# A change to a kernel

A Trainium2 kernel in raw Bass. Each change is traced through the code before it is run; then its result is given, and at the end why.

## The inputs

From the reference program:

~~~python
D_MODEL = 1024
BATCH = 1
SEQ = 256
DEPTH = 2
N_MEM = 256
EPS = 1e-6
ROPE_THETA = 10000.0
ATT_HEADS = 8
ATT_KV_HEADS = 2
ATT_HEAD_DIM = D_MODEL // ATT_HEADS
IDX_HEADS = 4
IDX_DIM = 64
TOPK_MAX = 256
Q_BLOCK = 128
GDN_HEADS = 8
GDN_DK = 128
GDN_DV = 128
CONV_K = 4
CHUNK = 64
XATT_HEADS = 4
XATT_HEAD_DIM = D_MODEL // XATT_HEADS
FF_DIM = -(-8 * D_MODEL // (3 * 256)) * 256
A_Q = ATT_HEADS * ATT_HEAD_DIM
A_KV = ATT_KV_HEADS * ATT_HEAD_DIM
I_Q = IDX_HEADS * IDX_DIM
I_K = IDX_DIM
I_W = IDX_HEADS
B_QK = GDN_HEADS * GDN_DK
B_V = GDN_HEADS * GDN_DV
B_QKV = 2 * B_QK + B_V
B_A = GDN_HEADS
B_B = GDN_HEADS
G_A = A_Q
G_B = B_V
IN_SPLITS = (A_Q, A_KV, A_KV, I_Q, I_K, I_W, B_QKV, B_A, B_B, G_A, G_B)
IN_COLS = A_Q + 2 * A_KV + I_Q + I_K + I_W + B_QKV + B_A + B_B + G_A + G_B
kernel_name = "hybrid_dsa_gdn_parallel_block"
_drawn_inputs = setup_inputs
def setup_inputs(seed: int = 0) -> dict:
    key = jax.random.key(seed)
    ks = jax.random.split(key, 24)
    f32 = jnp.float32
    def dense(k, shape, fan_in):
        return jax.random.normal(k, shape, f32) * (fan_in ** -0.5)
    def gain(k):
        return 1.0 + 0.02 * jax.random.normal(k, (DEPTH, D_MODEL), f32)
    x = jax.random.normal(ks[0], (BATCH, SEQ, D_MODEL), f32)
    mem = jax.random.normal(ks[1], (BATCH, N_MEM, D_MODEL), f32)
    offsets = jax.random.randint(ks[2], (BATCH, 1), 0, 1024, dtype=jnp.int32)
    positions = offsets + jnp.arange(SEQ, dtype=jnp.int32)[None, :]
    dt = jnp.exp(jax.random.uniform(ks[6], (DEPTH, GDN_HEADS), f32,
                                    jnp.log(0.001), jnp.log(0.1)))
    return {
        "x": x,
        "mem": mem,
        "positions": positions,
        "norm_mix_pre": gain(ks[3]),
        "w_in": dense(ks[4], (DEPTH, D_MODEL, IN_COLS), D_MODEL),
        "conv_w": 0.5 * jax.random.normal(ks[5], (DEPTH, CONV_K, B_QKV), f32),
        "a_log": jnp.log(jax.random.uniform(ks[7], (DEPTH, GDN_HEADS), f32, 1.0, 16.0)),
        "dt_bias": dt + jnp.log(-jnp.expm1(-dt)),
        "gdn_norm": 1.0 + 0.02 * jax.random.normal(ks[8], (DEPTH, GDN_DV), f32),
        "w_out": dense(ks[9], (DEPTH, A_Q, D_MODEL), A_Q),
        "norm_mix_post": gain(ks[10]),
        "norm_x_pre": gain(ks[11]),
        "norm_mem": gain(ks[12]),
        "w_xq": dense(ks[13], (DEPTH, D_MODEL, D_MODEL), D_MODEL),
        "w_xkv": dense(ks[14], (DEPTH, D_MODEL, 2 * D_MODEL), D_MODEL),
        "w_xo": dense(ks[15], (DEPTH, D_MODEL, D_MODEL), D_MODEL),
        "norm_x_post": gain(ks[16]),
        "norm_ffn_pre": gain(ks[17]),
        "w_gu": dense(ks[18], (DEPTH, D_MODEL, 2 * FF_DIM), D_MODEL),
        "w_down": dense(ks[19], (DEPTH, FF_DIM, D_MODEL), FF_DIM),
        "norm_ffn_post": gain(ks[20]),
    }
def setup_inputs(seed=0):
    import zlib
    import numpy as np
    out = dict(_drawn_inputs(seed))
    spreads = {}
    factors = {'norm_x_pre': 3.009, 'norm_x_post': 2.948, 'norm_ffn_post': 3.622}
    for name, (base, spread) in spreads.items():
        noise = np.random.default_rng([zlib.crc32(name.encode()), seed]).standard_normal(out[name].shape)
        drawn = base * np.exp(spread * noise) if base else spread * noise
        out[name] = __import__('jax').numpy.asarray(drawn.astype(out[name].dtype))
    for name, factor in factors.items():
        out[name] = (out[name] * factor).astype(out[name].dtype)
    return out
~~~

## The kernel

This version passes the check below. Parts that the changes do not touch are left out, as marked.

~~~python
from contextlib import ExitStack
import numpy as np
import concourse.bass as bass
from concourse import mybir
ALU = mybir.AluOpType
ACT = mybir.ActivationFunctionType
AX_X = mybir.AxisListType.X
F32 = mybir.dt.float32
F32R = mybir.dt.float32r
BF16 = mybir.dt.bfloat16
I32 = mybir.dt.int32
P = 128
D = 1024
KT = D // P
S = 256
TILES = S // P
DEPTH = 2
EPS = 1e-6
THETA = 10000.0
HEADS, KV_HEADS, DH = 8, 2, 128
# ... lines 21 to 23 left out
G_HEADS = 8
# ... lines 25 to 30 left out
SIZES = dict(q=HEADS * DH, k=KV_HEADS * DH, v=KV_HEADS * DH, iq=IDX_HEADS * IDX_DIM, ik=IDX_DIM, iw=IDX_HEADS,
             bq=D, bk=D, bv=D, ba=G_HEADS, bb=G_HEADS, ga=D, gb=D)
COL = dict(zip(SIZES, np.cumsum([0] + list(SIZES.values())[:-1]).tolist()))
# ... lines 34 to 39 stand in the diff
    first, more = layer == 0, layer + 1 < DEPTH
    return (
        (both("xk", 0, 1) + [("xk", 2, 0)] if first else both("xk", 1, 2))
        + both("iq", 0) + [("small", 0, 0)] + both("k", 0) + both("v", 0) + both("q", *range(4))
        + both("bk", *range(4)) + both("bq", *range(4)) + both("bv", *range(4)) + both("ga", *range(4)) + both("gb", *range(4))
# ... lines 45 to 54 left out
RAWS, HIGHS = 5, 4
# ... lines 56 to 63 left out
BLOCK = 32
BLOCKS = P // BLOCK
# ... lines 66 to 90 left out
        self.after = {}
        self.layer = 0
# ... lines 93 to 99 left out
    def at(self, layer, what):
        return self.sem, self.plan.marks.get((self.name, layer, what), 1)
def program(nc, plan, x_in, mem_in, pos_in, weights, params, pre_gains, post_gains, consts, consts_b, m_dram, t_dram, out):
    with ExitStack() as ctx:
# ... lines 104 to 141 left out
        conv_t = sb("conv", 3 * D * TILES)
        mem_low_t = sb("mem_low", D * TILES, F32R)
        th_t = sb("th", 1024)
# ... lines 145 to 155 left out
        selb_t = sb("sel_bias", TILES * S, BF16, conv_t, 2 * D * TILES)
        pre_gain_t = sb("pre_gain", D, F32, gates_t, 3 * D)
        mem_high_t = sb("mem_high", D * TILES, F32R, conv_t, 2 * D * TILES)
        after_t = sb("after", P, F32R)
# ... lines 160 to 186 left out
        after = const_t[:, C_AFTER:C_AFTER + P]
# ... lines 188 to 192 left out
        ident_b = constb_t[:, 0:P]
        decay_bias = constb_t[:, P:5 * P]
        gates = gates_t[:, :].rearrange("p (k t) -> p k t", t=S)
        conv = conv_t[:, :].rearrange("p (k t) -> p k t", t=S)
        th = th_t[:, :].rearrange("p (b n) -> p b n", b=2)
# ... lines 198 to 227 left out
        q_sums = sq_t[:, 512:512 + S]
# ... lines 229 to 234 left out
        kT = kd_t[:, :].rearrange("p (g t) -> p g t", g=KV_HEADS)
        v_tok = v_t[:, :].rearrange("p (c d) -> p c d", c=TILES)
        sel_bias = selb_t[:, :].rearrange("p (c s) -> p c s", c=TILES)
# ... lines 238 to 259 left out
        e_last, e_cum = tiny(8), tiny(8)
        ss_kq = tiny(32).rearrange("p (c b) -> p c b", c=TILES)
        rk, v_scale, d_k, m_scale, o_eps, k_scale0 = two(), two(), two(), two(), two(), tiny(8)
# ... lines 263 to 283 left out
        pe_gdn = steps("pe_gdn")
# ... lines 285 to 290 left out
        act_att = steps("act_att")
        act_gdn = steps("act_gdn")
# ... lines 293 to 297 left out
        dve_conv = steps("dve_conv")
        dve_att = steps("dve_att")
        dve_gdn = steps("dve_gdn")
# ... lines 301 to 311 left out
        def bank(what):
            return psum[:, plan.banks.get((plan.layer, what), 0), :]
        angles = y_t[:, 2 * S:6 * S].rearrange("p (w t) -> p w t", w=4)
        def tap(k, block):
# ... lines 316 to 326 left out
        def heads(ap, m):
            return ap.unsqueeze(1).broadcast_to([P, m, ap.shape[-1]])
# ... lines 329 to 375 left out
        def ahead(what, extra):
            return plan.after.get((plan.layer, what), 0) + extra
# ... lines 378 to 399 left out
        def _(pe):
# ... lines 401 to 410 left out
            for layer in range(DEPTH):
# ... lines 412 to 418 left out
                def claim(what, reader, banks=range(7), turns=True):
                    b = min(banks, key=lambda b: ((b - turn[0]) % 8))
                    if turns:
                        turn[0] = (b + 1) % 8
                    if b in last:
                        pe.wait_ge(*last[b][0].at(layer, last[b][1]))
                    last[b] = reader
                    plan.banks[layer, what] = b
                    return psum[:, b, :]
# ... lines 428 to 445 left out
                def wide(key, act, reader, banks=range(7), waits={}):
                    o = claim(key, reader, banks)
                    for b in range(2):
                        mm = wide_half(o[:, b * S:(b + 1) * S], HALF_AT[(layer,) + key + (b,)], act, {} if b else waits)
                        mm.then_inc(slots.sem, mark(slots, key if b else (key, "first")))
# ... lines 451 to 535 left out
                wide(("iq", 0), h, (dve_rope, "iq"), (4,), waits={4: dve_part.at(layer, ("h_low", "mix", 1, 1))})
# ... lines 537 to 545 left out
                for b in range(2):
                    w = weights_here(HALF_AT[layer, "v", 0, b])
                    for c in range(TILES):
                        for k4 in range(4):
                            k = 4 * b + k4
                            mm = product(o[:, c * 256:(c + 1) * 256], pick(h, lambda t: t[:, k, c * P:(c + 1) * P]),
                                         pick(w, lambda t: t[:, k4 * 256:(k4 + 1) * 256]), k == 0 and c == 0, k == KT - 1 and c == 1,
                                         skip_group_check=True)
# ... lines 554 to 557 left out
                for c in range(TILES):
                    keys = (c + 1) * P
# ... lines 560 to 575 left out
                def gram(kind, g, other, banks):
# ... lines 577 to 583 left out
                    mm.then_inc(pe_gdn.sem, mark(pe_gdn, what))
                pe.wait_ge(masks_loaded, 32)
                pe.wait_ge(after_ready, 1)
                for c in range(TILES):
                    pe.wait_ge(*dve_gate.at(layer, ("g_upto", c, 1)))
                    for hh in range(2):
                        what = ("decay", c, hh)
                        o = claim(what, (act_gdn, what))
                        for part in range(2):
                            mm = pe.matmul(o, after_t[:, :], g_upto[part][:, c, 4 * hh:4 * hh + 4, :], start=(part == 0), stop=(part == 1))
                        mm.then_inc(pe_gdn.sem, mark(pe_gdn, what))
                pe.matmul(misc[:, 32:40], after, g_tok[:, 0, :], start=True, stop=True)
                pe.matmul(misc[:, 40:48], upto, g_tok[:, 1, :], start=True, stop=True)\
                    .then_inc(pe_gdn.sem, mark(pe_gdn, "g_sums"))
                def squares():
                    pe.wait_ge(*act_conv.at(layer, ("sq", 7)))
                    o = claim("squares", (act_gdn, "q_sums"), (1,), False)
                    for r in range(2):
                        for n in range(BLOCKS):
# ... lines 603 to 614 stand in the diff
                    keys, n_h = (c + 1) * P, 4 // (c + 1)
# ... lines 616 to 631 stand in the diff
                        o = claim(what, (act_att, what), (j,))
                        pe.wait_ge(*act_att.at(layer, ("p", 0, j // 2)))
                        pe.wait_ge(*act_att.at(layer, ("p", 1, j)))
# ... lines 635 to 638 left out
                def second_half_transposes():
                    for j in range(HEADS // 4):
                        what = ("pt1", j)
                        o = claim(what, (act_att, what), (5 + j,), False)
                        for i in range(4):
# ... lines 644 to 650 stand in the diff
                        pe.wait_ge(*dve_conv.at(layer, ("silu", 3)))
                        for g in (2 * i, 2 * i + 1):
                            gram("kk", g, 0, ((0, 1, 5, 6)[g],))
                squares()
                second_half_transposes()
                turn[0] = 3
                hold("t_block", (5, 6), (act_gdn, "t_block"))
# ... lines 658 to 666 stand in the diff
                    pe.wait_ge(*act_copy.at(layer, "v"))
                    for j in range(HEADS // 2):
                        what = ("att", j)
                        grp_kv = 2 * j // (HEADS // KV_HEADS)
                        o = claim(what, (dve_att, what), beside)
                        pe.matmul(o, v_tok[:, 0, grp_kv * DH:(grp_kv + 1) * DH], pt0[:, 2 * j:2 * j + 2, :],
                                  start=True, stop=False, skip_group_check=True)
                        o2 = o.rearrange("p (h t) -> p h t", h=2)
                        mm = pe.matmul(o2[:, :, P:S], v_tok[:, 1, grp_kv * DH:(grp_kv + 1) * DH], pt1[:, 2 * j:2 * j + 2, :],
                                       start=False, stop=True, skip_group_check=True)
                        mm.then_inc(pe_att.sem, mark(pe_att, what))
                for g in range(4):
# ... lines 679 to 684 left out
                    if g == 0:
                        pe.wait_ge(*dve_conv.at(layer, ("silu", 11)))
                    for i in range(4):
                        tr = pe.transpose(o[:, i * P:(i + 1) * P], conv[:, 16 + 4 * hh + i, c * P:(c + 1) * P], ident)
                    tr.then_inc(pe_gdn.sem, mark(pe_gdn, what))
                for hh in range(2):
# ... lines 691 to 694 left out
                    tr.then_inc(pe_gdn.sem, mark(pe_gdn, what))
                pe.wait_ge(low_loaded, 16 * BLOCKS * (layer + 1))
                steps_done, memory_at = [0], [None, None]
                memory_keys = ([("xk", 2, 1)] if layer == 0 else []) + both("xk", 3)
                def memory_steps(n):
                    for s in range(steps_done[0], steps_done[0] + n):
                        half, k = divmod(s, KT)
                        key = memory_keys[half]
# ... lines 703 to 713 left out
                        if k == KT - 1:
                            mm.then_inc(slots.sem, mark(slots, {("xk", 3, 0): (("xk", 3), "first"), ("xk", 3, 1): ("xk", 3)}.get(key, key)))
                    steps_done[0] += n
                narrow = (0, 1, 4, 5, 6)
                def by_pair(what, reader, act):
# ... lines 719 to 723 left out
                    last_one.then_inc(pe_gdn.sem, mark(pe_gdn, what))
# ... lines 725 to 731 left out
                pe.wait_ge(up_loaded, 16 * BLOCKS * (layer + 1))
# ... lines 733 to 737 left out
                for hf in range(2):
                    pe.wait_ge(*dve_gdn.at(layer, ("t_low", 32, hf)))
                    for p in range(2):
# ... lines 741 to 746 left out
                        tr.then_inc(pe_gdn.sem, mark(pe_gdn, what))
                    for g in (2 * hf, 2 * hf + 1):
# ... lines 749 to 752 left out
                        mm.then_inc(pe_gdn.sem, mark(pe_gdn, what))
                    memory_steps(2)
                for g in range(4):
# ... lines 756 to 758 left out
                    pe.wait_ge(*act_gdn.at(layer, ("t_up", 32, g // 2, 1)))
                    for i in range(4):
                        mm = pe.matmul(o[64:P, i * 64:(i + 1) * 64], t_up[64:P, g, i, 64:P], prod[64:P, g, i, :], start=True, stop=True)
                    mm.then_inc(pe_gdn.sem, mark(pe_gdn, what))
                memory_steps(2)
                for g in range(4):
# ... lines 765 to 769 left out
                    tr.then_inc(pe_gdn.sem, mark(pe_gdn, what))
                memory_steps(2)
                def solve(g):
                    what = ("solved", g)
                    o = claim(what, (dve_gdn, ("v_new", g)), range(3))
                    pe.wait_ge(*act_gdn.at(layer, ("t_up", 64, g)))
# ... lines 776 to 778 left out
                    mm.then_inc(pe_gdn.sem, mark(pe_gdn, what))
                def read_out(g):
# ... lines 781 to 784 left out
                    mm.then_inc(pe_gdn.sem, mark(pe_gdn, what))
                for g in range(2):
                    solve(g)
                for g in range(2):
# ... lines 789 to 794 left out
                    mm.then_inc(pe_gdn.sem, mark(pe_gdn, what))
                for g in range(2):
                    what = ("ks", g)
                    o = claim(what, (dve_gdn, what), range(3))
                    pe.wait_ge(*act_gdn.at(layer, ("state", g)))
# ... lines 800 to 802 left out
                    mm.then_inc(pe_gdn.sem, mark(pe_gdn, what))
                for g in range(2):
                    read_out(g)
                for g in range(2):
# ... lines 807 to 811 left out
                    mm.then_inc(pe_gdn.sem, mark(pe_gdn, what))
# ... lines 813 to 824 left out
                for j in range(G_HEADS // 2):
# ... lines 826 to 834 left out
                    tr.then_inc(pe_gdn.sem, mark(pe_gdn, what))
# ... lines 836 to 953 left out
                def first_slot():
# ... lines 955 to 965 left out
                    def four(key, c, b, of_h, of_w):
                        for k4 in range(4):
                            k = 4 * b + k4
                            mm = pe.matmul(gate_up[key][:, c * 256:(c + 1) * 256], h[of_h][:, k, c * P:(c + 1) * P],
                                           w[key, b][of_w][:, k4 * 256:(k4 + 1) * 256],
                                           start=(c, b, of_h, of_w, k4) == (0, 0, 0, 0, 0), stop=(c, b, of_h, of_w, k4) == (1, 1, 1, 0, 3),
                                           skip_group_check=True)
# ... lines 973 to 1058 left out
        def _(act):
            act.dma_start(const_t[:, 0:N_FIRST], consts[:, 0:N_FIRST]).then_inc(consts_loaded, 16)
            act.dma_start(param_t[:, :], params[0]).then_inc(param_loaded, 16)
            for c in range(TILES):
                act.wait_ge(mem_loaded[c], 16)
                nc.scalar.activation(xn[:, c, :], mem_block(kx_t)[:, c, :], ACT.Square, scale=D ** -0.5, accum_out=ss[:, c:c + 1]).then_inc(mem_act, 1)
# ... lines 1065 to 1080 left out
            for layer in range(DEPTH):
                plan.layer = layer
                high_parts = lambda upto: highs(act, done, upto + HIGHS - 3)
# ... lines 1084 to 1177 left out
                def copy(out, src, producer, what, done, name, extra=3, **kw):
                    high_parts(ahead(what, extra))
                    act.wait_ge(*producer.at(layer, what))
                    nc.scalar.activation(out, src, ACT.Copy, **kw).then_inc(done.sem, done.mark(name))
# ... lines 1182 to 1185 left out
                if layer == 0:
                    highs(act, done, HIGHS)
                    for j in range(4):
                        act.wait_ge(mem_low_ready, 2 * j + 2)
                        nc.scalar.activation(flat(mem_feat[:, 2 * j:2 * j + 2, :]), psum[:, 4 + j, :], ACT.Copy).then_inc(mem_act, 1)
# ... lines 1191 to 1215 left out
                nc.scalar.activation(beta, small[:, :, 12:20], ACT.Tanh, scale=0.5).then_inc(act_gdn.sem, act_gdn.mark("beta"))
                nc.scalar.activation(a_exp, param_t[:, R_ALOG:R_ALOG + 8], ACT.Exp).then_inc(act_gdn.sem, act_gdn.mark("a"))
                act.wait_ge(*dve_gate.at(layer, "abs"))
                nc.scalar.activation(ga_e, ga_abs, ACT.Exp, scale=-1.0).then_inc(act_gdn.sem, act_gdn.mark("e"))
                act.wait_ge(*dve_gate.at(layer, "w"))
                nc.scalar.activation(ga_ln, ga_w, ACT.Ln).then_inc(act_gdn.sem, act_gdn.mark("ln"))
                copy(flat(v_tok), bank(("v", 0)), slots, ("v", 0), act_copy, "v", scale=0.5)
                for c in range(TILES):
                    keys = (c + 1) * P
                    if c == 1:
                        act.wait_ge(*dve_idx.at(layer, ("score", 0)))
                    for odd in range(2):
# ... lines 1228 to 1230 left out
                        nc.scalar.activation(idx_relu[:, odd:odd + 3:2, 0:keys],
                                             bank(what)[:, 0:2 * keys].rearrange("p (h s) -> p h s", h=2), ACT.Relu)\
                            .then_inc(act_att.sem, act_att.mark(what))
                for c in range(TILES):
                    for hh in range(2):
                        what = ("decay", c, hh)
                        high_parts(ahead(what, 3))
                        act.wait_ge(*pe_gdn.at(layer, what))
                        nc.scalar.activation(flat(decay[:, 2 * c + hh, :, :]), bank(what), ACT.Exp).then_inc(act_gdn.sem, act_gdn.mark(what))
                act.wait_ge(*pe_gdn.at(layer, "g_sums"))
                nc.scalar.activation(e_last, psum[:, 7, 32:40], ACT.Exp).then_inc(act_gdn.sem, act_gdn.mark("e_last"))
# ... lines 1242 to 1257 stand in the diff
                    nc.scalar.activation(flat(q_squares[:, 2 * j - 8:2 * j - 6, :]), flat(conv[:, 2 * j:2 * j + 2, :]), ACT.Square)\
                        .then_inc(act_conv.sem, act_conv.mark(("sq", j)))
# ... lines 1260 to 1271 stand in the diff
                        high_parts(ahead(("scores", c, j), 3))
                        act.wait_ge(*dve_att.at(layer, ("max", c, j)))
                        for i in range(n_h):
                            hd = n_h * j + i
                            ins = nc.scalar.activation((p0, p1)[c][:, hd, :], bank(("scores", c, j))[:, i * keys:(i + 1) * keys], ACT.Exp,
                                                       bias=nmx[:, c, hd:hd + 1], scale=DH ** -0.5, accum_out=psumr[:, c, hd:hd + 1])
                        ins.then_inc(act_att.sem, act_att.mark(("scores", c, j)))
                def normalise(c, j):
                    n_h = 4 // (c + 1)
                    act.wait_ge(*dve_att.at(layer, ("inv", c, j)))
                    for hd in range(n_h * j, n_h * (j + 1)):
                        pr = (p0, p1)[c][:, hd, :]
                        ins = nc.scalar.activation(pr, pr, ACT.Copy, scale=pinv[:, c, hd:hd + 1])
                    ins.then_inc(act_att.sem, act_att.mark(("p", c, j)))
                conv_step(4)
                conv_step(5)
                normalise(0, 0)
                conv_step(6)
                normalise(0, 1)
                conv_step(7)
                normalise(1, 0)
                normalise(1, 1)
                conv_step(8)
# ... lines 1295 to 1312 stand in the diff
                def gate(part, i, block0):
                    high_parts(ahead((part, i), 3))
# ... lines 1315 to 1322 stand in the diff
                    gate("gb", i, 8)
                    if i == 0:
                        act.wait_ge(*dve_gdn.at(layer, "t_block"))
                        nc.scalar.activation(t_block_low, t_psum.rearrange("p j i -> p i j"), ACT.Copy).then_inc(act_gdn.sem, act_gdn.mark("t_block_low"))
                        high_parts(ahead(("gb", 1), 1))
                        act.wait_ge(*act_gdn.at(layer, "t_block_low"))
                        act.dma_start(t_dram[SOLVERS:2 * SOLVERS, :], sq_t[SOLVERS:2 * SOLVERS, :]).then_inc(low_stored, 16)
                        nc.scalar.activation(t_block, t_psum, ACT.Copy).then_inc(act_gdn.sem, act_gdn.mark("t_block"))
                        act.wait_ge(*act_gdn.at(layer, "t_block"))
                        act.dma_start(t_dram[0:SOLVERS, :], sq_t[0:SOLVERS, :]).then_inc(up_stored, 16)
                    if i == 1:
                        act.wait_ge(low_stored, 16 * (layer + 1))
                        act.wait_ge(zeros_ready, 2 * (layer + 1))
                        for b in range(BLOCKS):
                            act.dma_start(blocks_of(rb_t, b), blocks_in(t_dram, BLOCKS + b)).then_inc(low_loaded, 16)
# ... lines 1338 to 1341 left out
                    if i >= 2:
                        act.wait_ge(*pe_gdn.at(layer, ("v_tok", i)))
# ... lines 1344 to 1360 left out
                for g in range(4):
# ... lines 1362 to 1365 left out
                    else:
                        act.wait_ge(*pe_gdn.at(layer, ("o", g)))
                        act.wait_ge(*dve_gdn.at(layer, ("rhs", 2 + g)))
                    nc.scalar.activation(th[:, g % 2, :], bank(("o", g)), ACT.Square).then_inc(act_gdn.sem, act_gdn.mark(("o_sq", g)))
# ... lines 1370 to 1426 left out
                for i in range(FF_SLOTS):
                    high_parts(ahead(("gate", i), 1 if i == 0 and layer + 1 == DEPTH else 3))
                    act.wait_ge(*(dve_ff.at(layer, ("sum", "gate", i)) if in_pairs(i) else slots.at(layer, ("gate", i))))
                    if i >= 2:
                        act.wait_ge(*dve_ff.at(layer, ("silu", i - 2)))
                    nc.scalar.activation(tanh_of(i), slot_of("gate", i), ACT.Tanh, scale=0.5).then_inc(act_ff.sem, act_ff.mark(("tanh", i)))
# ... lines 1433 to 1447 left out
        def _(pool):
            pool.wait_ge(consts_loaded, 16)
            for c in range(TILES):
                pool.wait_ge(mem_act, c + 1)
                nc.gpsimd.tensor_tensor(rs[:, c:c + 1], ss[:, c:c + 1], eps_col, ALU.add).then_inc(mem_pool, 1)
# ... lines 1453 to 1458 left out
            for layer in range(DEPTH):
                plan.layer = layer
                def rsqrt(sums, r, ready, what, name, more=eps_col):
                    pool.wait_ge(*ready.at(layer, what))
                    nc.gpsimd.tensor_tensor(r, sums, more, ALU.add).then_inc(pool_norm.sem, pool_norm.mark(("mean", name)))
                    pool.wait_ge(*pool_norm.at(layer, ("mean", name)))
                    nc.gpsimd.tensor_tensor(r, r, neghalf[:, 0:1], ALU.pow).then_inc(pool_norm.sem, pool_norm.mark(name))
                def prenorm(which, more=None, tiles=range(TILES)):
                    for c in tiles:
# ... lines 1468 to 1470 left out
                        nc.gpsimd.tensor_tensor(more_x[:, c:c + 1], ss_a[:, c:c + 1], eps_col, ALU.add).then_inc(pool_norm.sem, pool_norm.mark(("half_x", which, c)))
# ... lines 1472 to 1494 left out
                for c in range(TILES):
                    for hh in range(2):
                        low_parts(ahead(("decay", c, hh), 3))
                        pool.wait_ge(*act_gdn.at(layer, ("decay", c, hh)))
# ... lines 1499 to 1509 left out
                pool.wait_ge(*pe_att.at(layer, ("att", HEADS // 2 - 1)))
# ... lines 1511 to 1535 left out
        def _(dve):
# ... lines 1537 to 1585 left out
            for layer in range(DEPTH):
                plan.layer = layer
                def link(ins, done, name):
                    ins.then_inc(done.sem, done.mark(name))
                    dve.wait_ge(*done.at(layer, name))
# ... lines 1591 to 1663 left out
                def rotate(what, key, out, blocks, cos, half, name, buf):
# ... lines 1665 to 1667 left out
                    dve.wait_ge(*slots.at(layer, key))
# ... lines 1669 to 1676 left out
                def rotate_ik():
# ... lines 1678 to 1687 left out
                    V.tensor_tensor(ik[64:P], src, tmp, ALU.add).then_inc(dve_rope.sem, dve_rope.mark("ik_upper"))
# ... lines 1689 to 1702 left out
                dve.wait_ge(*act_gdn.at(layer, "e"))
# ... lines 1704 to 1707 left out
                dve.wait_ge(*act_gdn.at(layer, "ln"))
# ... lines 1709 to 1723 left out
                for c in range(TILES):
# ... lines 1725 to 1727 left out
                    keys = (c + 1) * P
                    val = idx_val[:, c, 0:keys]
# ... lines 1730 to 1732 left out
                    acc = bank(("logits", c, 1))[:, 0:keys]
                    acc_diag = acc[:, c * P:(c + 1) * P]
                    link(V.tensor_scalar(acc, idx_relu[:, 0, 0:keys], small[:, c, 0:1], None, ALU.mult), dve_idx, ("w0", c))
                    link(V.tensor_tensor(acc_diag, acc_diag, idx_bias, ALU.add), dve_idx, ("future", c))
                    for hd in range(1, IDX_HEADS):
                        link(V.scalar_tensor_tensor(out=val if hd == 3 else acc, in0=idx_relu[:, hd, 0:keys], scalar=small[:, c, hd:hd + 1], in1=acc,
# ... lines 1739 to 1748 stand in the diff
                        dve.drain()
                        V.max(top8, val)
                        dve.drain()
# ... lines 1752 to 1755 left out
                    if c == 1:
                        dve.wait_ge(*act_gdn.at(layer, "e_cum"))
                        V.tensor_scalar(sel_bias[:, c, 0:P], val[:, 0:P], TAKEN / 2, NEG, ALU.is_gt, ALU.mult)
                    link(V.tensor_scalar(picked, val[:, diag], TAKEN / 2, NEG, ALU.is_gt, ALU.mult), dve_idx, ("sel", c))
                    link(V.tensor_tensor(sel_bias[:, c, diag], picked, idx_bias, ALU.min), dve_idx, ("bias", c))
                def conv_taps(j):
                    low_parts(ahead(CONV_SLOTS[j], 2))
                    for d in range(1, CONV_K):
                        for b in range(2):
                            blk = 2 * j + b
                            if d == 1:
                                dve.wait_ge(*act_conv.at(layer, ("conv", j, 1)))
                            else:
                                dve.wait_ge(*dve_conv.at(layer, ("tap" if b else "tap_a", 4 - d, j)))
                            V.scalar_tensor_tensor(out=conv[:, blk, d:S], in0=bank(CONV_SLOTS[j])[:, b * S:(b + 1) * S - d],
                                                   scalar=tap(3 - d, blk), in1=conv[:, blk, d:S], op0=ALU.mult, op1=ALU.add)\
                                .then_inc(dve_conv.sem, dve_conv.mark(("tap" if b else "tap_a", 3 - d, j)))
# ... lines 1773 to 1784 stand in the diff
                    V.tensor_scalar(nmx[:, c, h0:h0 + n_h], mx[:, c, h0:h0 + n_h], -scale, None, ALU.mult)\
                        .then_inc(dve_att.sem, dve_att.mark(name))
                for j in range(4):
                    conv_step(j)
                for c in range(TILES):
                    keys, n_h = (c + 1) * P, 4 // (c + 1)
                    for j in range(HEADS // n_h):
# ... lines 1792 to 1797 stand in the diff
                        h0, n_h = 4 // (c + 1) * j, 4 // (c + 1)
                        dve.wait_ge(*act_att.at(layer, ("scores", c, j)))
                        V.reciprocal(pinv[:, c, h0:h0 + n_h], psumr[:, c, h0:h0 + n_h]).then_inc(dve_att.sem, dve_att.mark(("inv", c, j)))
                conv_step(5)
                conv_step(6)
                conv_step(7)
                def key_norms(c):
                    for hh in range(2):
                        g = 2 * c + hh
                        low_parts(ahead(("kk", g), 2))
                        dve.wait_ge(*pe_gdn.at(layer, ("kk", g)))
                        link(V.tensor_tensor(own, bank(("kk", g)).rearrange("p (h n) -> p h n", h=4), heads(ident, 4), ALU.mult), dve_gdn, ("own", g))
                        link(V.tensor_reduce(ss_kq[:, c, 4 * hh:4 * hh + 4], own, AX_X, ALU.add), dve_gdn, ("own_sum", g))
                    link(V.tensor_scalar(ss_kq[:, c, 0:8], ss_kq[:, c, 0:8], 4 * EPS, None, ALU.add), dve_gdn, ("ss_k", c))
                    link(V.reciprocal(rk_squared[:, c, :], ss_kq[:, c, 0:8]), dve_gdn, ("rk_squared", c))
                    link(V.tensor_tensor(m_scale[:, c, :], beta[:, c, :], rk_squared[:, c, :], ALU.mult), dve_gdn, ("m_scale", c))
                def gram(kind, g, dst, scale):
# ... lines 1815 to 1817 left out
                    dve.wait_ge(*pe_gdn.at(layer, (kind, g)))
                    for i in range(4):
                        ins = V.scalar_tensor_tensor(out=dst[:, g, i, :], in0=bank((kind, g))[:, i * P:(i + 1) * P],
                                                     scalar=scale[:, c, 4 * hh + i:4 * hh + i + 1], in1=decay[:, g, i, :],
                                                     op0=ALU.mult, op1=ALU.mult)
# ... lines 1823 to 1832 stand in the diff
                link(V.tensor_copy(rk_psum, rk), dve_gdn, "rk_psum")
                V.scalar_tensor_tensor(out=v_scale, in0=ss_kq[:, :, 0:8], scalar=0.5, in1=rk_psum, op0=ALU.mult, op1=ALU.mult)\
# ... lines 1835 to 1842 stand in the diff
                        rest = t_psum[:, 0:n, k + 1:BLOCK]
                        tmp = t_tmp[:, 0:n * m].rearrange("p (c i) -> p c i", c=n)
                        link(V.tensor_tensor(tmp, t_psum[:, 0:n, k:k + 1].broadcast_to([SOLVERS, n, m]),
                                             m_block[:, k:k + 1, k + 1:BLOCK].broadcast_to([SOLVERS, n, m]), ALU.mult), dve_gdn, ("outer", k))
                        ins = V.tensor_tensor(rest, rest, tmp, ALU.subtract)
                        link(ins, dve_gdn, "t_block" if k == BLOCK - 2 else ("rest", k))
# ... lines 1849 to 1854 stand in the diff
                        link(V.tensor_scalar(t_psum, m_block, -1.0, None, ALU.mult), dve_gdn, "t_start")
                        link(V.memset(t_diagonal, 1.0), dve_gdn, "t_diagonal")
# ... lines 1857 to 1860 left out
                for j in range(HEADS // 2):
# ... lines 1862 to 1865 left out
                    V.scalar_tensor_tensor(out=flat(y[:, 2 * j:2 * j + 2, :]), in0=flat(gates[:, 2 * j:2 * j + 2, :]), scalar=1.0,
                                           in1=bank(("att", j)), op0=ALU.add, op1=ALU.mult).then_inc(dve_att.sem, dve_att.mark(("att", j)))
                def by_head(out, what, scale, name):
                    low_parts(ahead(what, 2))
                    dve.wait_ge(*pe_gdn.at(layer, what))
# ... lines 1871 to 1877 left out
                for hf in range(2):
                    low_parts(ahead(("mt", 32, hf), 2))
                    dve.wait_ge(*pe_gdn.at(layer, ("mt", 32, hf)))
# ... lines 1881 to 1884 left out
                for hf in range(2):
                    low_parts(ahead(("tmt", 32, hf), 2))
                    dve.wait_ge(*pe_gdn.at(layer, ("tmt", 32, hf)))
# ... lines 1888 to 1891 left out
                for g in range(4):
                    dve.wait_ge(*pe_gdn.at(layer, ("mt", 64, g)))
                    V.tensor_copy(prod[64:P, g, :, :], bank(("mt", 64, g))[64:P, 0:256].rearrange("p (h n) -> p h n", h=4))\
                        .then_inc(dve_gdn.sem, dve_gdn.mark(("mt", 64, g)))
                for g in range(4):
                    dve.wait_ge(*pe_gdn.at(layer, ("tmt", 64, g)))
                    t = t_low[64:P, g, :, 0:64]
                    V.tensor_tensor(t, t, bank(("tmt", 64, g))[64:P, 0:256].rearrange("p (h n) -> p h n", h=4), ALU.subtract)\
# ... lines 1900 to 1907 stand in the diff
                    dve.wait_ge(*act_gdn.at(layer, ("o_sq", g)))
                    link(V.tensor_reduce(oss[:, c, s4], th[:, g % 2, :].rearrange("p (h n) -> p h n", h=4), AX_X, ALU.add), dve_gdn, ("oss", g))
                    V.scalar_tensor_tensor(out=oscale[:, c, s4], in0=oss[:, c, s4], scalar=1.0 / DH, in1=o_eps[:, c, s4],
                                           op0=ALU.mult, op1=ALU.add).then_inc(dve_gdn.sem, dve_gdn.mark(("o_mean", g)))
                for g in range(2):
                    pred = th[:, g, :].rearrange("p (h n) -> p h n", h=4)
                    by_head(pred, ("ks", g), e_cum[:, 4 * g:4 * g + 4], ("ks", g))
# ... lines 1915 to 1917 left out
                for g in range(2):
                    by_head(sq[:, g, :].rearrange("p (h n) -> p h n", h=4), ("qs", g), e_cum[:, 4 * g:4 * g + 4], ("qs", g))
# ... lines 1920 to 1927 left out
                for g in (2, 3):
                    dve.wait_ge(*pe_gdn.at(layer, ("o", g)))
# ... lines 1930 to 1936 left out
                def y_low(j):
                    dve.wait_ge(*act_part.at(layer, ("y", j)))
                    V.tensor_tensor(flat(y_parts[1][:, 2 * j:2 * j + 2, :]), bank(("yb", j)),
                                    flat(y_parts[0][:, 2 * j:2 * j + 2, :]).bitcast(F32), ALU.subtract).then_inc(dve_part.sem, dve_part.mark(("y_low", j)))
                for j in range(G_HEADS // 2):
                    low_parts(ahead(("yb", j), 2))
                    dve.wait_ge(*pe_gdn.at(layer, ("yb", j)))
# ... lines 1944 to 2021 left out
                for i in range(FF_SLOTS):
# ... lines 2023 to 2025 left out
                    if paired:
                        dve.wait_ge(*slots.at(layer, ("gate", i)))
                        V.tensor_reduce(ff_sum["gate"], ff_pair("gate"), AX_X, ALU.add).then_inc(dve_ff.sem, dve_ff.mark(("sum", "gate", i)))
# ... lines 2029 to 2046 left out
CONV_SLOTS = [(part, i) for part in ("bk", "bq", "bv") for i in range(4)]
# ... lines 2048 to 2050 left out
def flat(ap):
    return ap.rearrange("p a b -> p (a b)")
# ... lines 2053 to 2075 left out
    for layer in range(DEPTH):
# ... lines 2077 to 2083 left out
        for n, (at, name, i, b) in enumerate(ORDER):
# ... lines 2085 to 2104 left out
    for layer in range(DEPTH):
# ... lines 2106 to 2114 left out
    for layer in range(DEPTH):
# ... lines 2116 to 2137 left out
~~~

## The check

Each version is built for the chip and then run in the instruction-level simulator with its race detector on. The run must end, and the outputs must be finite and agree with the reference within bounds. A version can fail by a data race, a semaphore race, a deadlock, NaN or inf, wrong values, a read of memory that it has not written, or a refusal by the build. The simulator fills memory that was never written with NaN and refuses most reads of bytes that still belong to an earlier tile.

## Change 1, to the kernel above

~~~diff
--- before.py
+++ after.py
@@ -34,6 +34,7 @@
 HALF = KT * P
 FF_SLOTS = FF // 256
 FF_PAIR = {"gate": 2, "up": 0}
+TANH_SOONER = (3, 9, 10, 11)
 TOKENWISE = IDX_HEADS + 2 * G_HEADS
 both = lambda part, *which: [(part, i, b) for i in which for b in range(2)]
 def stream_of(layer):
@@ -603,12 +604,15 @@
                             mm = pe.matmul(o[n * BLOCK:(n + 1) * BLOCK, 0:S], pick_row(r), q_squares[:, 4 * r + n, :], start=(r == 0), stop=(r == 1))
                     mm.then_inc(pe_gdn.sem, mark(pe_gdn, "squares"))
                 def square_sums():
-                    o = claim("ss_q", (act_gdn, "ss_q"), (1,), False)
+                    o = claim("ss_q", (dve_gdn, "o_eps"), (2,), False)
+                    pe.wait_ge(*act_gdn.at(layer, "q_sums"))
                     for c in range(TILES):
                         tr = pe.transpose(o[:, c * P:(c + 1) * P], q_sums[:, c * P:(c + 1) * P], ident)
                     tr.then_inc(pe_gdn.sem, mark(pe_gdn, "ss_q"))
                 for i in range(4):
-                    wide(("bk", i), h, (dve_conv, ("tap", 0, i)))
+                    wide(("bk", i), h, (dve_conv, ("silu", i)))
+                pe.wait_ge(*act_gdn.at(layer, "e_cum"))
+                wide(("bq", 0), h, (dve_conv, ("silu", 4)))
                 for c in range(TILES):
                     pe.wait_ge(*dve_idx.at(layer, ("bias", c)))
                     pe.wait_ge(*dve_rope.at(layer, ("q", 3)))
@@ -616,16 +620,15 @@
                     for j in range(HEADS // n_h):
                         what = ("scores", c, j)
                         o = claim(what, (act_att, what))
+                        pe.matmul(o.rearrange("p (h s) -> p h s", h=n_h), ident_b, heads(sel_bias[:, c, 0:keys], n_h),
+                                  start=True, stop=False, skip_group_check=True)
                         for i in range(n_h):
                             hd = n_h * j + i
-                            pe.matmul(o[:, i * keys:(i + 1) * keys], q[:, hd, c * P:(c + 1) * P],
-                                      kT[:, hd // (HEADS // KV_HEADS), 0:keys], start=True, stop=False, skip_group_check=True)
-                            mm = pe.matmul(o[:, i * keys:(i + 1) * keys], ident_b, sel_bias[:, c, 0:keys],
-                                           start=False, stop=True, skip_group_check=True)
+                            mm = pe.matmul(o[:, i * keys:(i + 1) * keys], q[:, hd, c * P:(c + 1) * P],
+                                           kT[:, hd // (HEADS // KV_HEADS), 0:keys], start=False, stop=True, skip_group_check=True)
                         mm.then_inc(pe_att.sem, mark(pe_att, what))
-                pe.wait_ge(*act_gdn.at(layer, "e_cum"))
-                for i in range(4):
-                    wide(("bq", i), h, (dve_conv, ("tap", 0, 4 + i)))
+                for i in range(1, 4):
+                    wide(("bq", i), h, (dve_conv, ("silu", 4 + i)), (3 + i,))
                 def softmax_transposes():
                     for j in range(HEADS // 2):
                         what = ("pt0", j)
@@ -644,7 +647,7 @@
                             tr = pe.transpose(o[:, i * P:(i + 1) * P], p1[:, 4 * j + i, P:S], ident)
                         tr.then_inc(pe_att.sem, mark(pe_att, what))
                 for i in range(4):
-                    wide(("bv", i), h, (dve_conv, ("tap", 0, 8 + i)), ((2, 3, 4, 0)[i],))
+                    wide(("bv", i), h, (dve_conv, ("silu", 8 + i)), ((2, 3, 4, 0)[i],))
                     if i == 2:
                         softmax_transposes()
                     if i < 2:
@@ -658,9 +661,9 @@
                 beside = range(5)
                 pe.wait_ge(*dve_conv.at(layer, ("silu", 7)))
                 for g in range(4):
+                    if g == 1:
+                        square_sums()
                     gram("kq", g, 8, beside)
-                    if g == 0:
-                        square_sums()
                     wide(("ga", g), h, (act_gate, ("ga", g)), beside)
                 def attended():
                     pe.wait_ge(*act_att.at(layer, ("pt1", 1)))
@@ -1242,16 +1245,14 @@
                 nc.scalar.activation(e_cum, psum[:, 7, 40:48], ACT.Exp).then_inc(act_gdn.sem, act_gdn.mark("e_cum"))
                 def conv_last_tap(j):
                     key = CONV_SLOTS[j]
-                    high_parts(ahead(key, 2 if j == 10 else 3))
+                    high_parts(ahead(key, 2 if j == 10 else 1 if j == 11 else 3))
                     act.wait_ge(*slots.at(layer, key))
                     for b in range(2):
                         nc.scalar.activation(conv[:, 2 * j + b, :], bank(key)[:, b * S:(b + 1) * S], ACT.Copy,
                                              scale=tap(3, 2 * j + b)).then_inc(act_conv.sem, act_conv.mark(("conv", j, b)))
                 def conv_tanh(j):
                     act.wait_ge(*dve_conv.at(layer, ("tap", 0, j)))
-                    if j >= 2:
-                        act.wait_ge(*dve_conv.at(layer, ("silu", j - 2)))
-                    nc.scalar.activation(th[:, j % 2, :], flat(conv[:, 2 * j:2 * j + 2, :]), ACT.Tanh, scale=0.5)\
+                    nc.scalar.activation(bank(CONV_SLOTS[j]), flat(conv[:, 2 * j:2 * j + 2, :]), ACT.Tanh, scale=0.5)\
                         .then_inc(act_conv.sem, act_conv.mark(("tanh", j)))
                 def conv_square(j):
                     act.wait_ge(*dve_conv.at(layer, ("silu", j)))
@@ -1260,12 +1261,13 @@
                 def conv_step(j):
                     if j < 12:
                         conv_last_tap(j)
-                    if 1 <= j <= 12:
+                    if j >= 1 and j - 1 not in TANH_SOONER:
                         conv_tanh(j - 1)
                     if 6 <= j < 10:
                         conv_square(j - 2)
                 for j in range(4):
                     conv_step(j)
+                conv_tanh(3)
                 for c in range(TILES):
                     keys, n_h = (c + 1) * P, 4 // (c + 1)
                     for j in range(HEADS // n_h):
@@ -1295,18 +1297,20 @@
                 normalise(1, 2)
                 conv_step(9)
                 normalise(1, 3)
+                conv_tanh(9)
                 conv_step(10)
                 for j in range(HEADS // 2):
                     copy(flat(pt0[:, 2 * j:2 * j + 2, :]), bank(("pt0", j)), pe_att, ("pt0", j), act_att, ("pt0", j), 2)
+                high_parts(ahead(("bv", 2), 4))
+                conv_tanh(10)
                 act.wait_ge(*dve_gdn.at(layer, ("kk", 3)))
                 for b in range(BLOCKS):
                     act.dma_start(blocks_in(m_dram, b), blocks_of(m_t, b)).then_inc(m_stored, 16)
-                high_parts(ahead(("bv", 2), 3))
+                conv_step(11)
                 copy(q_sums, bank("squares")[:, 0:S], pe_gdn, "squares", act_gdn, "q_sums", 2)
                 for j in range(HEADS // 4):
                     copy(flat(pt1[:, 4 * j:4 * j + 4, :]), bank(("pt1", j)), pe_att, ("pt1", j), act_att, ("pt1", j), 2)
-                conv_step(11)
-                conv_step(12)
+                conv_tanh(11)
                 act.wait_ge(m_stored, 16 * BLOCKS * (layer + 1))
                 act.wait_ge(*pe_gdn.at(layer, ("decay", 1, 1)))
                 act.dma_start(vx_t[0:SOLVERS, 1024:2048], m_dram).then_inc(m_gathered, 16)
@@ -1315,8 +1319,6 @@
                     act.wait_ge(*slots.at(layer, (part, i)))
                     nc.scalar.activation(flat(gates[:, block0 + 2 * i:block0 + 2 * i + 2, :]), bank((part, i)), ACT.Tanh, scale=0.5)\
                         .then_inc(act_gate.sem, act_gate.mark((part, i)))
-                copy(ss_kq[:, :, 8:16].rearrange("p c (r n) -> p c r n", r=2),
-                     bank("ss_q")[:, 0:S].rearrange("p (c n r) -> p c r n", c=TILES, n=BLOCKS)[:, :, 0:2, :], pe_gdn, "ss_q", act_gdn, "ss_q", 2)
                 for i in range(4):
                     gate("ga", i, 0)
                 for i in range(4):
@@ -1739,10 +1741,10 @@
                                                     op0=ALU.mult, op1=ALU.add), dve_idx, ("score", c) if hd == 3 else ("w", c, hd))
                     for n in range(TOPK // 8):
                         low_parts(min(ahead(("logits", 0, 1), 2 + (14 * c + n) * 2 // 5), ahead(("bk", 1), 3)))
-                        if c == 1 and n == 4:
+                        if c == 1 and n == 3:
                             rotate_q(2)
                             V.memset(spare, 0.0)
-                        if c == 1 and n == 6:
+                        if c == 1 and n == 5:
                             low_parts(ahead(("bk", 0), 3))
                             rotate_q(3)
                             V.memset(spare, 0.0)
@@ -1773,12 +1775,12 @@
                 def conv_silu(j):
                     c2 = flat(conv[:, 2 * j:2 * j + 2, :])
                     dve.wait_ge(*act_conv.at(layer, ("tanh", j)))
-                    V.scalar_tensor_tensor(out=c2, in0=th[:, j % 2, :], scalar=1.0, in1=c2, op0=ALU.add, op1=ALU.mult)\
+                    V.scalar_tensor_tensor(out=c2, in0=bank(CONV_SLOTS[j]), scalar=1.0, in1=c2, op0=ALU.add, op1=ALU.mult)\
                         .then_inc(dve_conv.sem, dve_conv.mark(("silu", j)))
                 def conv_step(j):
                     if j < 12:
                         conv_taps(j)
-                    if j >= 1:
+                    if j >= 1 and j - 1 not in TANH_SOONER:
                         conv_silu(j - 1)
                 def row_max(scores, c, h0, n_h, scale, name):
                     link(V.tensor_reduce(mx[:, c, h0:h0 + n_h], scores, AX_X, ALU.max), dve_att, ("mx", name))
@@ -1792,6 +1794,8 @@
                         low_parts(ahead(("scores", c, j), 2))
                         dve.wait_ge(*pe_att.at(layer, ("scores", c, j)))
                         row_max(bank(("scores", c, j)).rearrange("p (h s) -> p h s", h=n_h), c, n_h * j, n_h, DH ** -0.5, ("max", c, j))
+                        if c == 0 and j == 0:
+                            conv_silu(3)
                 conv_step(4)
                 for c in range(TILES):
                     for j in range(2 * (c + 1)):
@@ -1823,10 +1827,15 @@
                     ins.then_inc(dve_gdn.sem, dve_gdn.mark((kind, g)))
                 for j in (8, 9):
                     conv_step(j)
+                    if j == 9:
+                        conv_silu(9)
                     key_norms(j - 8)
                     for g in (2 * j - 16, 2 * j - 15):
                         gram("kk", g, m_up, m_scale)
                 conv_step(10)
+                conv_silu(10)
+                conv_step(11)
+                conv_silu(11)
                 low_parts(ahead("squares", 2))
                 dve.wait_ge(*pool_gdn.at(layer, "rk"))
                 dve.wait_ge(*act_gdn.at(layer, "e_last"))
@@ -1835,8 +1844,6 @@
                     .then_inc(dve_gdn.sem, dve_gdn.mark("v_scale"))
                 V.tensor_tensor(k_scale0, rk_psum[:, 0, :], e_last, ALU.mult).then_inc(dve_gdn.sem, dve_gdn.mark("k_scale0"))
                 link(V.tensor_tensor(d_k, beta, rk_psum, ALU.mult), dve_gdn, "d_k")
-                for j in range(11, 13):
-                    conv_step(j)
                 def eliminate(steps):
                     for k in steps:
                         n, m = k, BLOCK - 1 - k
@@ -1849,6 +1856,10 @@
                 for g in range(4):
                     gram("kq", g, attn, rk)
                     if g == 0:
+                        dve.wait_ge(*pe_gdn.at(layer, "ss_q"))
+                        link(V.tensor_scalar(o_eps.rearrange("p c (r n) -> p c r n", r=2),
+                                             bank("ss_q")[:, 0:S].rearrange("p (c n r) -> p c r n", c=TILES, n=BLOCKS)[:, :, 0:2, :],
+                                             4 * EPS, DH * EPS, ALU.add, ALU.mult), dve_gdn, "o_eps")
                         for held in plan.held.get((layer, "t_block"), []):
                             dve.wait_ge(*held[0].at(layer, held[1]))
                         dve.wait_ge(m_gathered, 16 * (layer + 1))
@@ -1900,8 +1911,6 @@
                         .then_inc(dve_gdn.sem, dve_gdn.mark(("t_low", 64, g)))
                 for g in range(2):
                     by_head(v_new[:, g, :, :], ("solved", g), d_k[:, 0, 4 * g:4 * g + 4], ("v_new", g))
-                dve.wait_ge(*act_gdn.at(layer, "ss_q"))
-                link(V.tensor_scalar(o_eps, ss_kq[:, :, 8:16], 4 * EPS, DH * EPS, ALU.add, ALU.mult), dve_gdn, "o_eps")
                 def o_mean(g):
                     c, hh = g // 2, g % 2
                     s4 = slice(4 * hh, 4 * hh + 4)
~~~

### Trace

1. Hunks in diff order.
 - `TANH_SOONER = (3, 9, 10, 11)`, a constant.
 - `square_sums`: bank 1 becomes 2, its reader becomes DVE `o_eps`, and a `q_sums` wait is added.
 - Readers of `bk`, `bq` and `bv` banks: last tap becomes `silu`.
 - `bq` 0 and the `e_cum` wait move before the scores.
 - Scores: one broadcast bias matmul opens the bank, then the q·k products. `bq` 1..3 go to banks 4, 5, 6.
 - `square_sums` is called at g == 1, before `kq` 1.
 - ACT: `conv_last_tap(11)` look-ahead is 1; tanh output goes to the slot's PSUM bank; the `silu j-2` wait is removed; tanh 3, 9, 10, 11 and step 11 are re-placed; `high_parts` for `bv` 2 uses 4; the `ss_q` copy is removed.
 - DVE: q rotations at n = 3 and 5; silu reads PSUM; silu 3, 9, 10, 11 and step 11 move; `o_eps` is computed from the `ss_q` bank.

2. Scores matmul. For c = 0, keys = 128 and n_h = 4; for c = 1, keys = 256 and n_h = 2. Either way the output is 512 fp32 columns, one bank. `heads(sel_bias[:, c, 0:keys], n_h)` is [P, n_h, keys] with a repeated middle dimension, matching `o.rearrange("p (h s) -> p h s", h=n_h)`. Does each product accumulate? The PSUM page of the Trainium skill says the start matmul clears the bank's bits and sets those of the columns it writes; all 512 are written, so each `start=False` product adds. Only one start occurs in the bank. The sum is the same two terms in the other order.

3. `sel_bias` overlays `conv_t` at element 4096, which is block 16, the first of `bv` 0. Could ACT overwrite it while PE still reads? `conv_last_tap(8)` waits `slots` for `bv` 0, which PE issues after every score; the Trainium skill states that matmuls complete in program order. Ordered.

4. Tanh in PSUM. For slot j: ACT reads the bank and marks `("conv", j, 1)`. DVE taps wait for it and read the bank, ending in `("tap", 0, j)`. ACT waits for that mark and writes the bank. DVE waits `("tanh", j)` and reads it. PE's next claim waits `("silu", j)`. Every hand-over has a wait, so no two engines meet in the bank. `in0=bank(...)` is the only PSUM tensor input, with `c2` in SBUF, and the skill's limit is one. The width of 512 matches. The removed `silu j-2` wait protected the `th` halves, which this stage no longer uses; `conv_square` has its own silu wait.

5. Later release of banks may close a cycle. In particular, DVE performs silu 4 only in `conv_step(5)`, after taps 5, which need `bq` 1. If `bq` 0 sat in bank 4, `bq` 1 would wait for itself. Where is `bq` 0? `iq` is claimed at 4, so turn is 5. Between it and `bk` there appear one `small`, one `k`, one `v`, four `q`, four `logits` and four `decay`. Several of those claim lines are left out; `small` takes 5, and if the others all rotate over 0..6, that is 14 claims, two full rounds. Then `bk` 0..3 take 6, 0, 1, 2 and `bq` 0 takes 3. The scores take 4, 5, 6, 0, 1, 2. `bq` 1, 2, 3 in 4, 5, 6 wait for scores (0,0), (0,1), (1,0): no cycle.

6. Score claims: (1,0)..(1,3) reuse `bk` banks, needing silu 0..3. DVE does silu 0..2 in steps 1..3, and silu 3 after the maximum of scores (0,0), whose bank 4 was a decay bank. ACT runs `conv_tanh(3)` before the first exp. Score (1,3) therefore gets silu 3 without needing itself. `bq` 0 ahead of the scores needs its weights: for the high parts `conv_last_tap(3)` already asks 3 past `bk` 3. The `e_cum` wait depends on `g_sums`, issued earlier.

7. The `bv` stretch. `bv` 0 in bank 2 waits the exp of score (1,3). `kk` 0, 1 in banks 0, 1 wait exps. `bv` 1 in bank 3 waits silu 4. `kk` 2 in 5 waits silu 6; `kk` 3 in 6 waits silu 7, done in DVE step 8 after `bv` 0 only. `bv` 2 in bank 4 waits silu 5. `pt0` 2 and 3 in banks 2, 3 wait silu 8, 9. DVE does both in step 9; ACT supplies tanh 8 in step 9 and tanh 9 right after `normalise(1, 3)`, before any `pt0` copy. Open.

8. Look-ahead 4 at `bv` 2: does ACT wait for something that waits for ACT? `HIGHS` is 4, and `upto + HIGHS - 3` asks one half more than look-ahead 3, so it appears to need the first half of `bv` 3 consumed. Bodies of `highs` and the plan are left out. `bv` 3 claims bank 0, whose reader `pt0` 0 ACT has already copied by then. Its low parts are made by GpSimd, in lines left out. No printed wait returns to this ACT position.

9. Tail. ACT tanh 10 waits taps 10; DVE reaches those after `kk` 3. ACT then stores m, runs last tap 11 (`bv` 3), copies `q_sums` (squares follow `bv` 3 on PE, needing `sq` 7, done in ACT step 9), copies `pt1` from 5 and 6 (freed by `kk` 2, 3), and does tanh 11. DVE waits at silu 11 meanwhile; none of those ACT waits needs DVE beyond silu 10.

10. `kq`/`ga`: turn 3. `kq` 0 bank 3, `ga` 0 bank 4 (silu 10), `ss_q` bank 2 (`pt0` 2), `kq` 1 bank 0 (silu 11), `ga` 1 bank 1 (`q_sums`), `kq` 2 bank 2, waiting `o_eps`. The transposes read `q_sums`, and the added `pe.wait_ge(*act_gdn.at(layer, "q_sums"))` covers the wait lost with bank 1. DVE at g == 0 waits `ss_q`; PE gets there after `ga` 0, whose weights are requested before `kq` 0's wait. No cycle.

11. `o_eps`: the input view is [P, 2, 2, 4], c, r, n, the arrangement the removed copy used; output `p c (r n)` matches and the arithmetic is unchanged. No printed reader of `ss_kq[:, :, 8:16]` remains. `sq_t` is later rewritten by `t_block_low`, after DVE's `t_block`, itself after the `ss_q` wait.

12. Rotations at n = 3 and 5 follow fewer `low_parts` requests than before, and `V.memset(spare, 0.0)` plus `dve.drain()` still separate them from `V.max`. PE waits `("q", 3)` before scores, so earlier is harmless.

13. Weighing: the riskiest new access is tanh written into the matmul bank, closed by `("tap", 0, j)` before it and the `("silu", j)` reader after it. The residual risk is a deadlock through the unseen claim lines or `highs`. The forecast is a pass.

Verdict before the run: it passes the check (chance of passing: 86 in 100).

### Result

The version passed the check. It also gave the right result on a Trainium2 chip.

## Why change 1 passed

A near version failed with a data race:

~~~text
RaceCondition: Single-core race (core 0)
READ(sb_sq_82) without proper synchronization with prior op WRITE(sb_sq_82) which is Activation instruction #174, but this READ is only synchronized with Activation instructions through #170.
Prior Instruction I-9783 : ACT Activation wait:S[pe_gdn]>=10 out=[dt.float32@sb_sq_82_set+512:[[1024, 128], [1, 256]]] in=[dt.float32@psum_set+512:[[4096, 128], [1, 256]], 0, 1, 0] func=ActivationFunctionType.Copy  update:S[act_gdn]++1
[cut]
~~~

From that version to this one (the hunks that bear on the fault; 3 others are left out):

~~~diff
--- before.py
+++ after.py
@@ -606,4 +606,5 @@
                 def square_sums():
                     o = claim("ss_q", (dve_gdn, "o_eps"), (2,), False)
+                    pe.wait_ge(*act_gdn.at(layer, "q_sums"))
                     for c in range(TILES):
                         tr = pe.transpose(o[:, c * P:(c + 1) * P], q_sums[:, c * P:(c + 1) * P], ident)
~~~

The easiest place to break is `square_sums`. PE transposes `q_sums`, a slice of `sq_t` that ACT fills with `copy(q_sums, bank("squares")...)`.

The passing kernel had no explicit wait there. It claimed `ss_q` in bank `(1,)`, where `squares` had left `(act_gdn, "q_sums")` as reader, so `claim` itself waited for the copy. Moving `ss_q` to `(2,)` makes that claim wait for the `("pt0", 2)` copy instead, which ACT issues before the `q_sums` copy.

The line `pe.wait_ge(*act_gdn.at(layer, "q_sums"))` restores the order. The near version has the new bank without that line. Its message names an ACT Copy writing 256 columns of `sb_sq_82` at +512, the span of `sq_t[:, 512:512 + S]`. It waits `pe_gdn` >= 10, and four `decay`, `g_sums`, four `kk` and `squares` make ten.

The message does not name the reader, but the added wait stands on PE directly before the transposes, the only printed PE reads of `q_sums`. Which instruction #170 is cannot be told from the print: between the `pt0` copies and the `q_sums` copy ACT runs tanh 10, the four `m_dram` DMA starts and two copies of tap 11, but the body of `highs` and three hunks of the near version are left out.

The deciding rule is the race detector's, from the message: a read must be synchronized with the write before it. The code shows which wait was lost with the bank.

The trace in hindsight. Step 10 decided it: it names the added wait as cover for the one "lost with bank 1", which the near version's race bears out. Step 13 ranks the tanh written to PSUM as the riskiest access; the near run shows the `q_sums` read was the one that broke.

One clause of step 9 is false: "none of those ACT waits needs DVE beyond silu 10". `conv_tanh(11)` waits for `("tap", 0, 11)`, which DVE issues after silu 10, in `conv_step(11)`. It is harmless, because DVE issues those taps before it waits for tanh 11 in `conv_silu(11)`. The recount of the banks agrees: 14 claims bring the turn back to 6, scores take 4, 5, 6, 0, 1, 2, and `ss_q` takes bank 2.

Step 5 rested on left-out claim lines, step 8 on the unseen `highs`, and step 10 on the left-out part of DVE `gram` for "requested before `kq` 0's wait". The pass settles those deadlock doubts for the simulator; the separate chip run gave the right result.

To carry over. When a PSUM tile moves to another bank in a kernel whose bank claim also supplies a wait, check whether that wait ordered an SBUF read as well, and find the line that now does so.
